# A change to a kernel

A Trainium2 kernel in Tile. Each change is traced through the code before it is run; then its result is given, and at the end why.

## The inputs

From the reference program:

~~~python
D_MODEL = 1024
BATCH = 1
SEQ = 512
DEPTH = 1
DEC_BATCH = 1
DEC_SEQ = 1024
PAST_LEN = 128
D_FF = 2816
MIX_WIDTH = D_MODEL
RG_WIDTH = D_MODEL // 4
RG_HEADS = 4
RG_BW = RG_WIDTH // RG_HEADS
RG_C = 8.0
CONV_W = 4
CONV_LEFT = 2
ATT_HEADS = 4
HEAD_DIM = D_MODEL // 16
ATT_WIDTH = ATT_HEADS * 2 * HEAD_DIM
F_WIDTH = MIX_WIDTH - RG_WIDTH - ATT_WIDTH
F_GROUPS = 4
F_GW = F_WIDTH // F_GROUPS
Q_BLOCK = 128
SPLITS = [RG_WIDTH, 2 * RG_WIDTH, 2 * RG_WIDTH + ATT_WIDTH, 2 * RG_WIDTH + 2 * ATT_WIDTH, 2 * RG_WIDTH + 3 * ATT_WIDTH]
V_OFF = 2 * RG_WIDTH + 2 * ATT_WIDTH
IN_WIDTH = 2 * RG_WIDTH + 3 * ATT_WIDTH + F_WIDTH
ALPHA = (2.0 * DEPTH) ** 0.25
BETA = (8.0 * DEPTH) ** -0.25
LN_EPS = 1e-5
NORM_EPS = 1e-5
kernel_name = 'hymba_rglru_diffattn_fnet_macaron_encoder'
~~~

The reference program's inputs, by name, type and shape:

~~~text
x_prompt: float32 [1, 512, 1024]
x_sample: float32 [1, 1024, 1024]
ln_g: float32 [1, 3, 1024]
ln_b: float32 [1, 3, 1024]
ffn1_wg: float32 [1, 1024, 2816]
ffn1_wu: float32 [1, 1024, 2816]
ffn1_wd: float32 [1, 2816, 1024]
ffn2_wg: float32 [1, 1024, 2816]
ffn2_wu: float32 [1, 1024, 2816]
ffn2_wd: float32 [1, 2816, 1024]
w_in: float32 [1, 1024, 2304]
conv_w: float32 [1, 4, 256]
conv_b: float32 [1, 256]
rg_wa: float32 [1, 2, 4, 64, 64]
rg_ba: float32 [1, 2, 256]
rg_wx: float32 [1, 2, 4, 64, 64]
rg_bx: float32 [1, 2, 256]
rg_lambda: float32 [1, 2, 256]
lambda_qk: float32 [1, 4, 64]
subln_g: float32 [1, 128]
w_out: float32 [1, 1024, 1024]
~~~

## The kernel

This version passes the check below. Parts that the changes do not touch are left out, as marked.

~~~python
# ... lines 1 to 6 stand in the diff
import concourse.tile as tile
from concourse import mybir
from concourse.bass_utils import run_bass_kernel_spmd
from concourse.masks import make_identity
dt = mybir.dt
F32, F32R, F16, BF16 = dt.float32, dt.float32r, dt.float16, dt.bfloat16
# ... lines 13 to 15 left out
DRAM = bass.MemoryType.DRAM
P = 128
D = 1024
KD = D // P
FF = 2816
CH = 512
SEQS = (512, 1024)
RG, HEADS, HD = 256, 4, 64
ATT = HEADS * 2 * HD
# ... lines 25 to 28 left out
OFF_Q, OFF_K, OFF_V, OFF_F = 2 * RG, 2 * RG + ATT, 2 * RG + 2 * ATT, 2 * RG + 3 * ATT
PASSES = ((0, 0), (0, 1), (1, 0))
DIST0 = 896
NCH, TPC = 3, CH // P
QC = 256
EARLY, LATE = 3, 2
# ... lines 35 to 41 left out
BATCH = 4
POOLED = lambda t: t % 2 == 0
# ... lines 44 to 52 stand in the diff
HALF = ROWS // 2
HT = HALF // 2 * P
UNITS = 5
# ... lines 56 to 63 stand in the diff
def run(steps):
    for _ in steps:
        pass
class Steps:
    def __init__(self, *parts):
        self.parts, self.done = chain(*parts), 0
# ... lines 70 to 74 left out
def along(steps, others, share):
    for n, _ in enumerate(steps):
        while others.done < int(share(n)):
            next(others, None)
    run(others)
class Kernel:
# ... lines 81 to 86 stand in the diff
        return self.ps.tile([P] + shape, F32, tag=tag, name=tag, bufs=self.banks[tag])
    @contextmanager
# ... lines 89 to 95 stand in the diff
    def split(self, hi, lo, src):
        self.nc.scalar.copy(hi, src)
        self.nc.vector.tensor_sub(lo, src, f32(hi))
    def mm3(self, out, lhs, rhs, first, last, onto=False):
        for n, (l, r) in enumerate(PASSES):
# ... lines 101 to 107 stand in the diff
        return w
    def transposed(self, xt, col, x):
        ps = self.psum("big", [KD, P])
# ... lines 111 to 139 stand in the diff
            ts = range(t0, min(t0 + BATCH, part.stop))
            n = len(ts)
            st = self.tiny("st", [3, TPC])[:, :, :n]
            mean, var, rs = (st[:, i] for i in range(3))
            if sums.shape[2] > 1:
                nc.vector.tensor_reduce(mean, sums[:, t0:t0 + n], axis=mybir.AxisListType.X, op=ALU.add)
                nc.vector.tensor_scalar(mean, mean, -1.0 / D, None, op0=ALU.mult)
            else:
                nc.vector.tensor_scalar(mean, sums[:, t0:t0 + n, 0], -1.0 / D, None, op0=ALU.mult)
            for t in ts:
                k = t - t0
                nc.scalar.activation(self.slot("b", [D], BF16), rows[t], AF.Square, bias=mean[:, k:k + 1],
                                     accum_out=var[:, k:k + 1])
            nc.vector.tensor_scalar(var, var, 1.0 / D, EPS / ALPHA ** 2, op0=ALU.mult, op1=ALU.add)
# ... lines 154 to 218 stand in the diff
        sums = self.consts.tile([P, 2, HALF, 1], F32, name=f"sums{n}")
        def load(p):
            ws = []
            for w in (wg, wu):
                raw = self.slot("w", [KD, PAIR])
                nc.sync.dma_start(raw, w[:, p * PAIR:(p + 1) * PAIR].rearrange("(k p) f -> p k f", p=P))
                ws.append(raw)
            return ws
        def load_down(p):
# ... lines 228 to 241 stand in the diff
                if k == 0:
                    x = s.a12
# ... lines 244 to 253 stand in the diff
                    nc.vector.tensor_sub(x, s.a12, s.s2)
                elif k == 5:
                    x = s.s2
                    nc.vector.tensor_sub(x, s.a11, s.a21)
                else:
                    x = s.a22
                w = self.slot("a", [2, h, P], F32R)
                self.split(w[:, 0], w[:, 1], x)
                return w
        def quarter():
            return self.slot("t", [HT])
        def product(ps, w, k, onto=False):
# ... lines 266 to 299 stand in the diff
                nc.scalar.activation(g, x, AF.Silu)
                got[i, j] = g
            else:
                g = got[i, j]
# ... lines 304 to 307 left out
        def down(got, ws, t, last):
            j, sl = t // 3, slice(t % 3 * P, (t % 3 + 1) * P)
            pd = self.psum("big", [D])
            for dh in range(2):
                cols = slice(dh * CH, (dh + 1) * CH)
                for i in range(2):
                    self.mm3(pd[:, cols], lambda l: got[i, j][:, l, sl], lambda r: ws[i][:, r, cols], i == 0, i == 1)
# ... lines 315 to 326 stand in the diff
                    w, k = todo.pop(0)
# ... lines 328 to 384 stand in the diff
        w_in = self.ins["w_in"][0]
        def block(off, out):
            made = []
            def prepare():
                made.append(self.weights(w_in[:, off:off + P].rearrange("(k p) f -> p k f", p=P)))
            def chunk(c):
                xt, w = xts[c](), made[0]
                ps = self.psum("big", [CH])
                for k in range(KD):
                    self.mm3(ps, lambda l: w[:, l, k, :], lambda r: xt[r][:, k, :], k == 0, k == KD - 1)
                q, c0 = CHUNKS[c]
                out(q, slice(c0, c0 + CH), ps)
# ... lines 397 to 410 stand in the diff
                else:
                    self.split(e[0], e[1], ps)
                for l in range(2):
                    nc.sync.dma_start(f32(self.scr["qk", q, h, j])[l, :, sl], f32(e[l]))
                self.projected.append((h, j, q, sl))
            return out
        def values(j):
# ... lines 418 to 421 left out
            def chunk(c):
                xt = xts[c]()
                q, c0 = CHUNKS[c]
                for t in range(TPC):
                    ps = self.psum("big", [2 * P])
# ... lines 427 to 433 stand in the diff
        blocks = [block(o + j * P, plain(n, j)) for n, o in (("rx", 0), ("rg", RG)) for j in range(2)]
        blocks += [block(OFF_F + j * P, plain("f", j)) for j in range(2)]
        blocks += [values(j) for j in range(2)]
# ... lines 437 to 442 stand in the diff
                if n == EARLY - 1 and c + 1 < NCH:
                    xts[c + 1]()
                chunk(c)
                yield
        for prepare, chunk in blocks[EARLY:-LATE]:
# ... lines 448 to 451 left out
        for prepare, _ in blocks[-LATE:]:
# ... lines 453 to 457 left out
    def rglru_consts(self):
        nc, ins, c = self.nc, self.ins, self.consts
# ... lines 460 to 471 left out
        l4, z, e, s2, poly = v[:, 5], v[:, 0], v[:, 1], v[:, 2], v[:, 3]
# ... lines 473 to 485 left out
        nc.vector.scalar_tensor_tensor(z, poly, 2.0, z, op0=ALU.mult, op1=ALU.add)
        self.cl = c.tile([P, 2, 2, 2], F32, name="cl")
        for j in range(2):
# ... lines 489 to 495 stand in the diff
            for hf in range(2):
                for d in range(2):
                    s = slice(hf * HD, (hf + 1) * HD)
                    nc.sync.dma_start(raw[s, d, g, :, s], self.ins[n][0][d, hf::2].rearrange("c i j -> i c j"))
        self.split(gw[0], gw[1], raw)
        return gw
    def rglru(self, q, S, gw):
# ... lines 503 to 518 stand in the diff
            hs = []
# ... lines 520 to 526 stand in the diff
                        nc.scalar.activation(o[:, c * CH:(c + 1) * CH], ps, AF.Sigmoid, bias=self.ba[:, d, g, cb:cb + 1])
# ... lines 528 to 534 stand in the diff
                nc.vector.scalar_tensor_tensor(m, m, 1.0, r, op0=ALU.add, op1=ALU.mult)
                nc.scalar.activation(m, m, AF.Sqrt, scale=SQ_SCALE)
                nc.vector.scalar_tensor_tensor(i, i, SQ_SCALE ** -0.5, xc, op0=ALU.mult, op1=ALU.mult)
                nc.vector.tensor_mul(i, i, m)
                if d == 0:
                    nc.vector.tensor_tensor_scan(m, a, i, 0.0, op0=ALU.mult, op1=ALU.add)
                else:
                    nc.vector.tensor_tensor_scan(m[:, ::-1], a[:, ::-1], i[:, ::-1], 0.0, op0=ALU.mult, op1=ALU.add)
# ... lines 543 to 562 stand in the diff
        self.lam = c.tile([P, 4], F32, name="lam")
        sm, self.nlam, self.subg = self.lam[:, 0:2], self.lam[:, 2:3], self.lam[:, 3:4]
        nc.vector.tensor_reduce(sm, lq[:, 0::2, :], axis=mybir.AxisListType.X, op=ALU.add)
        nc.scalar.activation(sm, sm, AF.Exp)
        nc.vector.tensor_sub(self.nlam, sm[:, 1:2], sm[:, 0:1])
        nc.vector.tensor_scalar_add(self.nlam, self.nlam, -LAM_INIT)
        nc.sync.dma_start(self.subg, self.ins["subln_g"][0][:, None])
# ... lines 570 to 576 stand in the diff
    def attention(self, blocks, dist, others):
        nc = self.nc
        JQ = QC // P
        def ready(q, h):
            if q == 1 and h > 0:
                return (1, KD - 1, 0) in self.mixed
            return len(self.projected) >= (2 * NCH * (h + 1) if q == 0 and h < HEADS - 1 else 2 * NCH * (HEADS - 1) + 2)
        def load(q, h):
            while not ready(q, h):
                next(others)
            S = SEQS[q]
            if S > CH:
# ... lines 589 to 595 stand in the diff
                nc.sync.dma_start(f32(qs[s]), f32(self.scr["qk", q, h, 0])[i].rearrange("(c p) s -> p c s", p=HD))
                yield
                for hl in range(2):
                    nc.sync.dma_start(f32(kd[s, hl]), f32(self.scr["qk", q, h, 1])[hl].rearrange("(c p) s -> p c s", p=HD))
                    yield
            nc.sync.dma_start(vv, self.scr["v", q][:, :, h * P:(h + 1) * P].rearrange("t p e -> p t e"))
        packs, chunks, pairs = {}, {}, []
        def scores(q, h, qb):
            S = SEQS[q]
            slope = 2.0 ** (-2 * (h + 1))
            qs, kd, _ = packs[q, h]
            j = qb % JQ
            if j == 0:
                zz = self.tiny("zz", [JQ, 2])
# ... lines 610 to 618 stand in the diff
            for c in range(2):
                ps = self.psum("big", [S]) if S > CH else both[:, c]
                for kc in range(S // CH):
# ... lines 622 to 631 left out
        def weigh(q, h, qb, sb, mx):
            NB, j = SEQS[q] // P, qb % JQ
            chunk = chunks[q, h, qb // JQ]
# ... lines 635 to 641 stand in the diff
                    chunk[1] = pairs[0][:, qb // JQ % 2]
            wt = chunk[1]
# ... lines 644 to 646 left out
            ps = self.psum("big", [NB, P])
# ... lines 648 to 651 left out
        def values(q, h, qc):
            NB = SEQS[q] // P
            zz, wt = chunks.pop((q, h, qc))
            vv = packs[q, h][2]
# ... lines 656 to 662 stand in the diff
            ms = self.tiny("ms", [2, JQ])
            nc.vector.scalar_tensor_tensor(ms[:, 0], zz[:, :, 0], EPS, zz[:, :, 0], op0=ALU.mult, op1=ALU.mult)
            yield
# ... lines 666 to 670 left out
            yield
            pb = self.psum("mm", [QC])
# ... lines 673 to 679 stand in the diff
        heads = list(dict.fromkeys((q, h) for q, h, _ in blocks))
        loads = [load(*head) for head in heads]
        run(loads[0])
        yield
        ahead, tails = [], []
        for n, block in enumerate(blocks):
# ... lines 686 to 699 left out
            yield
        for tail in tails:
            run(tail)
# ... lines 703 to 712 stand in the diff
            pieces = [(0, fp)]
            if H > N:
# ... lines 715 to 721 stand in the diff
            return fs
        ahead = folded(0)
        yield
# ... lines 725 to 730 left out
        for cb in range(2):
            fs, ab = ahead, abs_[cb]
            if cb == 0:
                ahead = folded(1)
            for t in range(0, S // P, 2):
                ps = self.psum("big", [2, 2 * P])
                for i in range(2):
# ... lines 738 to 744 stand in the diff
        def table():
            if order:
                tabs.append(self.slot("r", [2, 2, N], F32R))
                nc.sync.dma_start(f32(tabs[-1]), f32(self.scr["dft", q])[order.pop(0)])
        table()
        for tiles, sl, mirror in parts:
# ... lines 751 to 755 left out
            for t in tiles:
                table()
                tab = tabs.pop(0)
                for cs in range(2):
                    for cb in range(2):
                        self.mm3(pss[cb][:, cs if mirror else 0], lambda l: abs_[cb][l][:, t, cs * P:(cs + 1) * P],
                                 lambda r: tab[:, cs, r], t == tiles[0] and cs == 0 and (mirror or cb == 0),
# ... lines 763 to 769 stand in the diff
                    for i, to in enumerate((sl, mirror)):
                        self.split(ys[cb][0][:, to], ys[cb][1][:, to], c[:, i])
# ... lines 772 to 779 left out
    def out_proj(self, c, src, accs, beside=None):
        nc = self.nc
        w_out = self.ins["w_out"][0]
        q, c0 = CHUNKS[c]
        if beside:
# ... lines 785 to 792 stand in the diff
        for e in (0, 1, 6, 7, 2, 3, 4, 5):
            parts = range(c0, c0 + CH, QC) if 2 <= e < 6 else (c0,)
            while not all((q, e, s) in self.mixed for s in parts):
                yield
            nc.sync.dma_start(f32(yt[e]), f32(self.scr["y", q, e])[:, :, c0:c0 + CH].rearrange("a p s -> p a s"))
# ... lines 798 to 804 stand in the diff
            for t in range(TPC):
                ps = self.psum("mm", [2 * P])
# ... lines 807 to 813 stand in the diff
                nc.vector.scalar_tensor_tensor(x, ps, 1.0 / ALPHA, x, op0=ALU.mult, op1=ALU.add,
                                               accum_out=self.sums[:, c, t, dq:dq + 1])
                if beside:
                    nc.sync.dma_start(beside[t][:, sl], x)
                yield
    def run(self):
        tc, nc, ins = self.tc, self.nc, self.ins
        with ExitStack() as ctx:
            self.consts = c = ctx.enter_context(tc.tile_pool(name="consts", bufs=1))
            self.small = ctx.enter_context(tc.tile_pool(name="small", bufs=4))
            dram = ctx.enter_context(tc.tile_pool(name="dram", bufs=1, space=DRAM))
# ... lines 825 to 830 stand in the diff
            nc.vector.memset(self.ones, 1.0)
            self.sums = c.tile([P, NCH, TPC, 4], F32, name="sums")
            self.scr, self.projected, self.mixed = {}, [], {}
            for q, S in enumerate(SEQS):
                for n in ("rx", "rg", "f"):
                    self.scr[n, q] = dram.tile([2, P, S], F32, name=f"{n}_{q}")
# ... lines 837 to 850 left out
            def tables():
                yield
                pieces = [(self.scr["chan", q].rearrange("a p n -> p a n"), ins["chan"][q].rearrange("a p n -> p a n"))
                          for q in range(2)]
                pieces += [(self.scr["dft", q][t, :, cs], ins[f"dft{q}"][t, :, cs])
                           for q in range(2) for t in range(ins[f"dft{q}"].shape[0]) for cs in range(2)]
                for n, (to, table) in enumerate(pieces):
                    b = self.slot("b", [2, FN], F32R)
                    nc.gpsimd.dma_start(b, table)
# ... lines 860 to 902 stand in the diff
    return b.astype(np.uint32).view(np.float32)
# ... lines 904 to 915 left out
    for q, S in enumerate(SEQS):
        t = []
        for tiles, sl, _ in fourier_parts(S):
# ... lines 919 to 933 left out
    arrays, ins = {}, {}
# ... lines 935 to 937 left out
        ins[name] = nc.dram_tensor(f"in_{name}", a.shape, dt.from_np(a.dtype), kind="ExternalInput").ap()
    outs = [nc.dram_tensor(f"out_{i}", (1, S, D), F32, kind="ExternalOutput").ap() for i, S in enumerate(SEQS)]
# ... lines 940 to 943 left out
~~~

## The check

Each version is built for the chip and then run in the instruction-level simulator with its race detector on. The run must end, and the outputs must be finite and agree with the reference within bounds. A version can fail by a data race, a semaphore race, a deadlock, NaN or inf, wrong values, a read of memory that it has not written, or a refusal by the build. The simulator fills memory that was never written with NaN and refuses most reads of bytes that still belong to an earlier tile. Tile gives a tile its slot at its first write; tiles of one tag take their slots in the order in which the code first writes them, while other ready work may be reordered; a deadlock over slots is found when the kernel is built. The race detector takes semaphore waits and drains, with what follows from them, as order. Queue order serves between TensorE's matmuls and transposes, except in the row-tile case below; on another engine it does not order a compute instruction's write after an earlier compute instruction's read, whatever the distance. It also counts as data races, when nothing orders them, two engines on one PSUM bank and 32-partition quadrant, reads included; two matmuls from different row tiles of one tiling mode into one bank and quadrant; and two Pool instructions in which different Q7 cores both read or both write the same 16 partitions, the cores being counted from each operand's start partition. A wait on an engine's compute instruction covers its earlier compute instructions. Most reads of SBUF or PSUM bytes last written under another tensor's name are refused, padding included.

## Change 1, to the kernel above

~~~diff
--- before.py
+++ after.py
@@ -1,6 +1,6 @@
 import math
 from contextlib import ExitStack, contextmanager
-from itertools import chain, islice
+from itertools import chain, cycle, islice
 import numpy as np
 import concourse.bacc as bacc
 import concourse.bass as bass
@@ -44,9 +44,10 @@
 MIXER = lambda nc, q, qb: nc.vector
 LOOK = (2, 3)
 CHUNKS = ((0, 0), (1, 0), (1, CH))
-SLOTS = {"xt": 6, "w": 5}
-MIXER_SLOTS = {"a": 14, "r": 2, "b": 3}
-FFN_SLOTS = {"a": 12, "b": 3, "t": 8, "h": 5}
+SLOTS = {"xt": 6, "w": 5, "x": 6, "p": 2, "a": 5, "b": 2, "d": 2}
+TURNS, TURNS_LATE = "axaxapaxaxapx", "apaxaapax"
+MIXER_SLOTS = {"r": 2, "m": 4}
+FFN_SLOTS = {"t": 6, "h": 5}
 MIXER_BANKS = {"big": 3, "mm": 2}
 FFN_BANKS = {"up": 4, "big": 2}
 ROWS = sum(SEQS) // P
@@ -56,8 +57,9 @@
 PAIR = 2 * P
 NP = FF // PAIR
 SEVEN = range(7)
+STAGE = 2
 PREP = 3
-SCRATCH = 4096
+SCRATCH = 2048
 SQ_SCALE = 2.0 ** 64
 def f32(ap):
     return ap.bitcast(F32)
@@ -81,6 +83,10 @@
     def __init__(self, tc, ins, outs):
         self.tc, self.nc, self.ins, self.outs = tc, tc.nc, ins, outs
     def slot(self, tag, shape, dtype=F32):
+        if tag == "any":
+            tag = next(self.turns)
+        elif tag == "any_b":
+            tag = next(self.turns_b)
         pool, bufs = (self.shared, SLOTS) if tag in SLOTS else (self.pool, self.slots)
         return pool.tile([P] + shape, dtype, tag=tag, name=tag, bufs=bufs[tag])
     def psum(self, tag, shape):
@@ -89,7 +95,7 @@
     def phase(self, name, slots, banks):
         with self.tc.tile_pool(name=name, bufs=1, reuse_waits="tile") as self.pool, \
                 self.tc.tile_pool(name=f"{name}_ps", bufs=1, space=PSUM, reuse_waits="tile") as self.ps:
-            self.slots, self.banks = slots, banks
+            self.slots, self.banks, self.raw = slots, banks, "r" if "r" in slots else "a"
             yield
     def tiny(self, tag, shape):
         return self.small.tile([P] + shape, F32, tag=tag, name=tag)
@@ -101,7 +107,7 @@
             self.nc.tensor.matmul(out, lhs(l), rhs(r), start=first and n == 0, stop=last and n == 2, skip_group_check=onto)
     def weights(self, src):
         _, a, b = src.shape
-        raw = self.slot("r", [a, b])
+        raw = self.slot(self.raw, [a, b])
         self.nc.sync.dma_start(raw, src)
         w = self.slot("w", [2, a, b], F32R)
         self.split(w[:, 0], w[:, 1], raw)
@@ -111,29 +117,45 @@
         for k in range(KD):
             self.nc.tensor.transpose(ps[:, k, :], x[:, k * P:(k + 1) * P], self.ident)
         self.split(xt[0][:, :, col:col + P], xt[1][:, :, col:col + P], ps)
-    def load_rows(self, src):
+    def load_rows(self, src, tag):
         xs = []
         for row in src:
-            x = self.slot("a", [D])
+            x = self.slot(tag, [D])
             self.nc.sync.dma_start(x, row)
             xs.append(x)
         return xs
-    def columns(self, rows, ready=lambda: None, after=lambda: None):
+    def columns(self, rows):
         made = []
         def get():
             if not made:
-                ready()
                 made.append([self.slot("xt", [KD, CH], F32R) for _ in range(2)])
                 for t, x in enumerate(rows()):
                     self.transposed(made[0], t * P, x)
-                after()
             return made[0]
         return get
-    def ln_params(self, i):
-        p = self.slot("w", [2, D])
-        for j, n in enumerate(("ln_g", "ln_b")):
-            self.nc.sync.dma_start(p[:, j, :], self.ins[n][0][i:i + 1, :].to_broadcast([P, D]))
-        return p
+    def columns_to(self, rows, to):
+        for t, row in enumerate(rows):
+            x, = self.load_rows([row], "p")
+            yield
+            xt = [self.slot("a", [KD, P], F32R) for _ in range(2)]
+            self.transposed(xt, 0, x)
+            for l in range(2):
+                self.nc.sync.dma_start(f32(to[l])[:, :, t * P:(t + 1) * P], f32(xt[l]))
+            yield
+    def columns_from(self, src):
+        made = []
+        def get():
+            if not made:
+                made.append([self.slot("xt", [KD, CH], F32R) for _ in range(2)])
+                for x, l in zip(made[0], src):
+                    self.nc.sync.dma_start(f32(x), f32(l))
+            return made[0]
+        return get
+    def ln_params(self, i, tag):
+        ps = [self.slot(tag, [D]) for _ in range(2)]
+        for p, n in zip(ps, ("ln_g", "ln_b")):
+            self.nc.sync.dma_start(p, self.ins[n][0][i:i + 1, :].to_broadcast([P, D]))
+        return ps
     def layer_norm(self, rows, sums, params, dst=None, part=range(TPC)):
         nc = self.nc
         for t0 in part[::BATCH]:
@@ -154,65 +176,75 @@
             nc.gpsimd.tensor_tensor(rs, var, self.mhalf[:, :n], op=ALU.pow)
             for t in ts:
                 a, k = rows[t], t - t0
-                nc.vector.scalar_tensor_tensor(a, a, mean[:, k:k + 1], params[:, 0, :], op0=ALU.add, op1=ALU.mult)
+                nc.vector.scalar_tensor_tensor(a, a, mean[:, k:k + 1], params[0], op0=ALU.add, op1=ALU.mult)
             for t in ts:
                 a, k = rows[t], t - t0
                 if POOLED(t):
                     nc.scalar.activation(a, a, AF.Identity, scale=rs[:, k:k + 1])
-                    nc.gpsimd.tensor_add(a, a, params[:, 1, :])
+                    nc.gpsimd.tensor_add(a, a, params[1])
                 else:
-                    nc.vector.scalar_tensor_tensor(a, a, rs[:, k:k + 1], params[:, 1, :], op0=ALU.mult, op1=ALU.add)
+                    nc.vector.scalar_tensor_tensor(a, a, rs[:, k:k + 1], params[1], op0=ALU.mult, op1=ALU.add)
                 if dst is not None:
                     STORE(nc, t).dma_start(dst[t], a)
-    def turned(self, rows):
-        fs = []
-        for x in rows:
-            ps = self.psum("big", [KD, P])
-            for k in range(KD):
-                self.nc.tensor.transpose(ps[:, k, :], x[:, k * P:(k + 1) * P], self.ident)
-            f = self.slot("a", [KD, P])
-            self.nc.scalar.copy(f, ps)
-            fs.append(f)
-        return fs
-    def seven(self, turned):
+    def seven(self, rows, store, order, add):
         nc = self.nc
+        h = KD // 2
+        for n, r in order:
+            x, y = rows(r)
+            xa, xb, ya, yb = x[:, :CH], x[:, CH:], y[:, :CH], y[:, CH:]
+            if n == 2:
+                add.tensor_tensor(xa, ya, xa, op=ALU.subtract)
+            elif n == 3:
+                add.tensor_tensor(xa, yb, xa, op=ALU.subtract)
+            elif n == 5:
+                add.tensor_tensor(ya, yb, ya, op=ALU.subtract)
+            elif n == 6:
+                add.tensor_tensor(xb, xb, xa, op=ALU.subtract)
+            v = (xb, xa, xa, xa, yb, ya, xb)[n]
+            ps = self.psum("big", [KD, P])[:, :h]
+            for k in range(h):
+                nc.tensor.transpose(ps[:, k, :], v[:, k * P:(k + 1) * P], self.ident)
+            store(n, r, ps)
+            yield
+    def operands(self):
         xt = [self.slot("xt", [UNITS, 2, HT], F32R) for _ in range(6)]
         h = KD // 2
-        def store(n, r, x):
+        def pieces(n):
             done = 0
             while done < h:
                 u = n * h + done
                 m = min(h - done, UNITS - u % UNITS)
-                to = xt[u // UNITS][:, u % UNITS:u % UNITS + m, :, r * P:(r + 1) * P]
-                self.split(to[:, :, 0], to[:, :, 1], x[:, done:done + m])
+                yield done, done + m, xt[u // UNITS][:, u % UNITS:u % UNITS + m]
                 done += m
+        def store(n, r, ps):
+            for k0, k1, to in pieces(n):
+                to = to[:, :, :, r * P:(r + 1) * P]
+                self.split(to[:, :, 0], to[:, :, 1], ps[:, k0:k1])
         def operand(n, k):
             u = n * h + k
             return xt[u // UNITS][:, u % UNITS]
-        def steps():
-            t1s, t2s = [], []
-            for n in SEVEN:
-                for r, (f, g) in enumerate(turned):
-                    b11, b21, b12, b22 = f[:, :h], f[:, h:], g[:, :h], g[:, h:]
-                    if n in (0, 1, 4):
-                        store(n, r, (b21, b11, None, None, b22)[n])
-                        continue
-                    if n == 2:
-                        nc.vector.tensor_sub(b11, b12, b11)
-                        x = b11
-                    elif n == 3:
-                        nc.vector.tensor_sub(b11, b22, b11)
-                        x = b11
-                    elif n == 5:
-                        nc.vector.tensor_sub(b12, b22, b12)
-                        x = b12
-                    else:
-                        nc.vector.tensor_sub(b21, b21, b11)
-                        x = b21
-                    store(n, r, x)
-                yield
-        return operand, steps()
-    def ffn(self, n, which, src, dst, first=None, beside=iter(()), meanwhile=iter(())):
+        return pieces, store, operand
+    def operands_to(self, rows, scr, order):
+        def store(n, r, ps):
+            e = self.slot("a", [KD // 2, 2, P], F32R)
+            self.split(e[:, :, 0], e[:, :, 1], ps)
+            self.nc.sync.dma_start(f32(scr[n])[:, :, :, r * P:(r + 1) * P], f32(e))
+        return self.seven(rows, store, order, self.nc.vector)
+    def operands_from(self, scr):
+        pieces, _, operand = self.operands()
+        for n in SEVEN:
+            for k0, k1, to in pieces(n):
+                self.nc.sync.dma_start(f32(to), f32(scr[n])[:, k0:k1])
+        return operand
+    def pairs(self, src):
+        held = {}
+        def get(r):
+            if r not in held:
+                held.clear()
+                held[r] = self.load_rows([src[r], src[r + HALF // 2]], "p")
+            return held[r]
+        return get
+    def ffn(self, n, which, src, dst, scr, first=False, beside=iter(()), staged=iter(()), meanwhile=iter(())):
         nc = self.nc
         h = KD // 2
         wg, wu, wd = (self.ins[f"ffn{n}_{w}"][0] for w in ("wg", "wu", "wd"))
@@ -228,14 +260,16 @@
             out = []
             for i in range(2):
                 f0 = p * PAIR + i * P
-                raw = self.slot("a", [D])
-                nc.sync.dma_start(raw, wd[f0:f0 + P, :])
                 w = self.slot("w", [2, D], F32R)
-                self.split(w[:, 0], w[:, 1], raw)
+                for c0 in range(0, D, CH):
+                    raw = self.slot("d", [CH])
+                    nc.sync.dma_start(raw, wd[f0:f0 + P, c0:c0 + CH])
+                    self.split(w[:, 0, c0:c0 + CH], w[:, 1, c0:c0 + CH], raw)
                 out.append(w)
             return out
         class Weights:
-            def __init__(s, raw):
+            def __init__(s, raw, room=None):
+                s.room = room or (lambda: self.slot("b", [h, P]))
                 s.a11, s.a21 = raw[:, :h, :P], raw[:, :h, P:]
                 s.a12, s.a22 = raw[:, h:, :P], raw[:, h:, P:]
             def made(s, k):
@@ -244,10 +278,10 @@
                 elif k == 1:
                     x = s.a11
                 elif k == 2:
-                    x = s.s1 = self.slot("b", [h, P])
+                    x = s.s1 = s.room()
                     nc.vector.tensor_add(x, s.a21, s.a22)
                 elif k == 3:
-                    x = s.s2 = self.slot("b", [h, P])
+                    x = s.s2 = s.room()
                     nc.vector.tensor_sub(x, s.s1, s.a11)
                 elif k == 4:
                     x = s.s1
@@ -266,34 +300,41 @@
             for c in range(h):
                 x = operand(k, c)
                 self.mm3(ps, lambda l: w[:, l, c, :], lambda r: x[:, r], not onto and c == 0, c == h - 1, onto)
-        def up(p, m, w, got, between):
+        def up(m, w, got, between):
             b = self.psum("up", [CH])[:, :HT]
             product(b, w(), 0)
+            yield
             a = self.psum("up", [CH])[:, :HT]
             product(a, w(), 1)
             s = quarter()
             nc.scalar.copy(s, a)
             nc.vector.tensor_add(s, s, b)
             out(m, got, 0, 0, s)
+            yield
             c = self.psum("up", [CH])[:, :HT]
             product(c, w(), 2)
             p5 = quarter()
             nc.scalar.copy(p5, c)
             between()
+            yield
             product(a, w(), 3, True)
             s = quarter()
             nc.scalar.copy(s, a)
+            yield
             product(c, w(), 4, True)
             nc.vector.tensor_add(s, s, c)
             out(m, got, 0, 1, s)
             between()
+            yield
             product(a, w(), 5, True)
             nc.scalar.copy(s2 := quarter(), a)
             nc.vector.tensor_add(s2, s2, p5)
             out(m, got, 1, 1, s2)
             between()
+            yield
             product(a, w(), 6, True)
             out(m, got, 1, 0, a)
+            yield
         def out(m, got, i, j, x):
             if m == 0:
                 g = x if (i, j) != (1, 0) else quarter()
@@ -315,12 +356,11 @@
             acc = {"accum_out": sums[:, half, t, :]} if last else {}
             nc.vector.scalar_tensor_tensor(accs[t], pd, 0.5 / ALPHA, accs[t], op0=ALU.mult, op1=ALU.add, **acc)
         def norm(half, accs, parts):
-            params = self.ln_params(which)
+            params = self.ln_params(which, "p")
             for part in parts:
                 self.layer_norm(accs, sums[:, half], params, dst[half * HALF:(half + 1) * HALF], part)
                 yield
-        def prepared(ws):
-            todo = [(w, k) for w in ws for k in SEVEN]
+        def prepared(todo):
             made = []
             def get():
                 while todo and len(made) <= PREP:
@@ -328,57 +368,71 @@
                     made.append(w.made(k))
                 return made.pop(0)
             return get
+        ready = iter(())
         if first:
-            operand = first
-            accs = self.load_rows(src[:HALF])
+            rows = self.load_rows(src[:HALF], "x")
+            raws = load(0)
+            _, store, operand = self.operands()
+            ready = self.seven(lambda r: rows[r::3], store, [(k, r) for k in SEVEN for r in range(3)], nc.gpsimd)
+            run(islice(ready, 6))
         else:
             raws = load(0)
-            accs = self.load_rows(src[:HALF])
-            operand, steps = self.seven([self.turned(accs[r::3]) for r in range(3)])
-            run(steps)
-        norms = iter(())
+            operand = self.operands_from(scr[0])
+        staging = self.operands_to(self.pairs(src[HALF:]), scr[1], [(k, r) for r in range(3) for k in SEVEN])
+        norms = accs = None
         for half in range(2):
-            if first or half:
-                raws = load(0)
             tiles = []
             for p in range(NP):
-                w = prepared([Weights(r) for r in raws])
                 got = {}
+                rooms = [[], []]
+                if not p:
+                    both = [self.slot("p", [2, h, P]) for _ in raws]
+                    rooms = [[iter((b[:, 0], b[:, 1])).__next__] for b in both]
+                left = [Weights(r, *room) for r, room in zip(raws, rooms)]
                 def between():
                     if tiles:
                         tiles.pop(0)()
-                    else:
+                    elif norms:
                         next(norms, None)
-                up(p, 0, w, got, between)
-                if p + 1 < NP:
-                    raws = load(p + 1)
-                if half and p == 0:
-                    run(norms)
-                    accs = self.load_rows(src[HALF:])
-                ws = load_down(p)
-                up(p, 1, w, got, between)
-                while tiles:
-                    between()
-                next(beside, None)
-                tiles = [lambda got=got, ws=ws, t=t, last=p == NP - 1: down(got, ws, t, last) for t in range(HALF)]
-            if half == 0:
-                fs = [self.turned(self.load_rows(src[HALF:][r::3])) for r in range(3)]
-                operand, steps = self.seven(fs)
-                next(steps)
-                next(steps)
-                for _ in steps:
-                    if tiles:
-                        tiles.pop(0)()
+                    if STAGE <= p:
+                        next(staging, None)
+                if p:
+                    w = prepared([(x, k) for x in left for k in SEVEN])
+                    products = chain(*(up(m, w, got, between) for m in range(2)))
+                else:
+                    w = prepared([(x, k) for k in SEVEN for x in left])
+                    products = chain.from_iterable(zip(up(0, w, got, between), up(1, w, got, between)))
+                for i, _ in enumerate(products):
+                    if not p and i % 2:
+                        run(islice(ready, 3))
+                    if i == len(SEVEN) - 1:
+                        if p + 1 < NP:
+                            raws = load(p + 1)
+                        ws = load_down(p)
                 while tiles:
                     tiles.pop(0)()
+                if p == 0:
+                    if norms:
+                        run(norms)
+                    accs = self.load_rows(src[half * HALF:(half + 1) * HALF], "x")
+                next(beside, None)
+                order = range(HALF) if p < NP - 1 else (3, 0, 1, 2, 4, 5)
+                tiles = [lambda got=got, ws=ws, t=t, last=p == NP - 1: down(got, ws, t, last) for t in order]
+            run(staging)
+            if half == 0:
+                raws = load(0)
+                operand = self.operands_from(scr[1])
+                for tile in tiles:
+                    tile()
                 norms = norm(0, accs, [range(0, 3), range(3, 6)])
+                staging = staged
             else:
                 run(beside)
-                params = norm(1, accs, [range(t, t + 1) for t in range(HALF)])
+                norms = norm(1, accs, [range(t, t + 1) for t in order])
                 for tile in tiles:
                     next(meanwhile, None)
                     tile()
-                    next(params)
+                    next(norms)
                 run(meanwhile)
     def project(self, xts):
         nc = self.nc
@@ -397,14 +451,14 @@
             return prepare, chunk
         def plain(name, j):
             def out(q, sl, ps):
-                e = self.slot("b", [CH])
+                e = self.slot("any_b", [CH])
                 nc.scalar.copy(e, ps)
                 nc.sync.dma_start(self.scr[name, q][j, :, sl], e)
             return out
         def queries_or_keys(h, j):
             sc = HD ** -0.5 * 2.0 ** (2 * (h + 1))
             def out(q, sl, ps):
-                e = [self.slot("b", [CH], F32R) for _ in range(2)]
+                e = [self.slot("any_b", [CH], F32R) for _ in range(2)]
                 if j == 0:
                     nc.scalar.mul(e[0], ps, sc)
                     nc.vector.scalar_tensor_tensor(e[1], ps, sc, f32(e[0]), op0=ALU.mult, op1=ALU.subtract)
@@ -427,7 +481,7 @@
                     for k in range(KD):
                         self.mm3(ps, lambda l: xt[l][:, k, t * P:(t + 1) * P], lambda r: made[k // 4][:, r, k % 4, :],
                                  k == 0, k == KD - 1)
-                    e = self.slot("b", [2 * P])
+                    e = self.slot("any_b", [2 * P])
                     nc.scalar.copy(e, ps)
                     nc.sync.dma_start(self.scr["v", q][c0 // P + t, :, j * 2 * P:(j + 1) * 2 * P], e)
             return prepare, chunk
@@ -437,6 +491,7 @@
         blocks += [block(o + h * P, queries_or_keys(h, j)) for h in range(HEADS) for j, o in enumerate((OFF_Q, OFF_K))]
         for prepare, _ in blocks[:EARLY]:
             prepare()
+            yield
         for c in range(NCH):
             xts[c]()
             for n, (_, chunk) in enumerate(blocks[:EARLY]):
@@ -489,7 +544,7 @@
             nc.vector.tensor_scalar(self.cl[:, j].rearrange("p a b -> p (a b)"), z, (-8.0, 8.0)[j], None, op0=ALU.mult)
     def rglru_gates(self):
         nc = self.nc
-        gw = [self.slot("a", [2, 2, 2, P], F32R) for _ in range(2)]
+        gw = [self.slot("m", [2, 2, 2, P], F32R) for _ in range(2)]
         raw = self.slot("r", [2, 2, 2, P])
         nc.vector.memset(raw, 0.0)
         for g, n in enumerate(("rg_wa", "rg_wx")):
@@ -503,16 +558,16 @@
         nc = self.nc
         nch = S // CH
         for cb in range(2):
-            rx = self.slot("a", [S])
+            rx = self.slot("any", [S])
             nc.sync.dma_start(rx, self.scr["rx", q][cb])
-            xc = self.slot("a", [S])
+            xc = self.slot("any", [S])
             nc.vector.tensor_scalar(xc, rx, self.cw[:, 2, cb:cb + 1], self.cb[:, cb:cb + 1], op0=ALU.mult, op1=ALU.add)
             for j, o in ((0, -2), (1, -1), (3, 1)):
                 d, s = slice(max(0, -o), S - max(0, o)), slice(max(0, o), S + min(0, o))
                 nc.vector.scalar_tensor_tensor(xc[:, d], rx[:, s], self.cw[:, j, cb:cb + 1], xc[:, d], op0=ALU.mult, op1=ALU.add)
             xs = []
             for c in range(nch):
-                x = self.slot("a", [2, CH], F32R)
+                x = self.slot("any", [2, CH], F32R)
                 self.split(x[:, 0], x[:, 1], xc[:, c * CH:(c + 1) * CH])
                 xs.append(x)
             yield
@@ -520,7 +575,7 @@
             for d in range(2):
                 gates = []
                 for g in range(2):
-                    o = self.slot("a", [S])
+                    o = self.slot("any", [S])
                     for c in range(nch):
                         ps = self.psum("mm", [CH])
                         self.mm3(ps, lambda l: gw[l][:, d, g, cb, :], lambda r: xs[c][:, r], True, True)
@@ -528,7 +583,7 @@
                     gates.append(o)
                     yield
                 r, i = gates
-                a, m = self.slot("a", [S]), self.slot("a", [S])
+                a, m = self.slot("any", [S]), self.slot("any", [S])
                 nc.scalar.activation(a, r, AF.Exp, scale=self.cl[:, 0, d, cb:cb + 1])
                 nc.scalar.activation(r, r, AF.Tanh, scale=self.cl[:, 1, d, cb:cb + 1])
                 nc.vector.tensor_mul(m, a, a)
@@ -543,20 +598,20 @@
                 hs.append(m)
                 yield
             nc.vector.tensor_add(hs[0], hs[0], hs[1])
-            g = self.slot("a", [S])
+            g = self.slot("any", [S])
             nc.sync.dma_start(g, self.scr["rg", q][cb])
             nc.scalar.activation(g, g, AF.Gelu_apprx_tanh)
             nc.vector.tensor_mul(g, g, hs[0])
             for c in range(nch):
                 sl = slice(c * CH, (c + 1) * CH)
-                y = self.slot("a", [2, CH], F32R)
+                y = self.slot("any", [2, CH], F32R)
                 self.split(y[:, 0], y[:, 1], g[:, sl])
                 nc.sync.dma_start(f32(self.scr["y", q, cb])[:, :, sl].rearrange("a p s -> p a s"), f32(y))
                 self.mixed[q, cb, c * CH] = 1
             yield
     def attention_consts(self):
         nc, c = self.nc, self.consts
-        lq = self.slot("b", [4, HD])
+        lq = self.slot("any_b", [4, HD])
         nc.sync.dma_start(lq.rearrange("p a b -> p (a b)"),
                           self.ins["lambda_qk"][0].rearrange("a b -> (a b)")[None, :].to_broadcast([P, 4 * HD]))
         nc.vector.tensor_mul(lq[:, 0::2, :], lq[:, 0::2, :], lq[:, 1::2, :])
@@ -570,7 +625,7 @@
         nc.vector.tensor_scalar(self.subg, self.subg, 1.0 - LAM_INIT, None, op0=ALU.mult)
     def distances(self):
         nc = self.nc
-        t, d = (self.slot("a", [DIST0 + SEQS[1]], F16) for _ in range(2))
+        t, d = (self.slot("m", [DIST0 + SEQS[1]], F16) for _ in range(2))
         nc.gpsimd.iota(t, pattern=[[-1, DIST0 + SEQS[1]]], base=DIST0, channel_multiplier=1, allow_small_or_imprecise_dtypes=True)
         nc.vector.scalar_tensor_tensor(d, t, -1.0, t, op0=ALU.mult, op1=ALU.min)
         return d
@@ -589,7 +644,7 @@
                 qv, kd = self.slot("xt", [4, S], F32R), self.slot("xt", [2, 2, S], F32R)
                 qs, vv = qv[:, 0:2], f32(qv[:, 2]).rearrange("p (b e) -> p b e", e=P)
             else:
-                qs, kd, vv = self.slot("a", [2, S], F32R), self.slot("w", [2, 2, S], F32R), self.slot("a", [S // P, P])
+                qs, kd, vv = self.slot("any", [2, S], F32R), self.slot("w", [2, 2, S], F32R), self.slot("any", [S // P, P])
             packs[q, h] = qs, kd, vv
             for i in range(2):
                 s = slice(i * HD, (i + 1) * HD)
@@ -610,9 +665,9 @@
                 chunks[q, h, qb // JQ] = [zz, None]
             zz = chunks[q, h, qb // JQ][0]
             if S > CH:
-                sb = [self.slot("a", [S]) for _ in range(2)]
+                sb = [self.slot("any", [S]) for _ in range(2)]
             else:
-                sb = self.slot("a", [2, S])
+                sb = self.slot("any", [2, S])
                 sb = [sb[:, c] for c in range(2)]
                 both = self.psum("big", [2, S])
             mx = self.tiny("mx", [4])
@@ -635,7 +690,7 @@
             zz = chunk[0]
             if j == 0:
                 if NB * QC == D:
-                    chunk[1] = self.slot("a", [NB, QC])
+                    chunk[1] = self.slot("any", [NB, QC])
                 else:
                     if qb % (2 * JQ) == 0:
                         pairs[:] = [self.slot("xt", [2, NB, QC])]
@@ -656,7 +711,7 @@
             po = self.psum("mm", [QC])
             for kb in range(NB):
                 nc.tensor.matmul(po, vv[:, kb, :], wt[:, kb, :], start=kb == 0, stop=kb == NB - 1)
-            o = self.slot("b", [2, QC])
+            o = self.slot("any_b", [2, QC])
             o, sq = o[:, 0], o[:, 1]
             nc.scalar.copy(o, po)
             nc.scalar.square(sq, po)
@@ -673,7 +728,7 @@
             for j in range(JQ):
                 nc.tensor.transpose(pb[:, j * P:(j + 1) * P], ms[:, 1, j:j + 1].to_broadcast([P, P]), self.ident)
             nc.vector.scalar_tensor_tensor(o, o, self.subg, pb, op0=ALU.mult, op1=ALU.mult)
-            y = self.slot("b", [2, QC], F32R)
+            y = self.slot("any_b", [2, QC], F32R)
             self.split(y[:, 0], y[:, 1], o)
             nc.sync.dma_start(f32(self.scr["y", q, 2 + h])[:, :, qc * QC:(qc + 1) * QC].rearrange("a p s -> p a s"), f32(y))
             self.mixed[q, 2 + h, qc * QC] = 1
@@ -703,10 +758,10 @@
     def fnet(self, q, S):
         nc = self.nc
         H, N = S // 2, FN
-        ct = self.slot("a", [2, 2 * P], F32R)
+        ct = self.slot("any", [2, 2 * P], F32R)
         nc.sync.dma_start(f32(ct), f32(self.scr["chan", q]).rearrange("a p n -> p a n"))
         def folded(cb):
-            f, fp = self.slot("a", [S]), self.slot("a", [S])
+            f, fp = self.slot("any", [S]), self.slot("any", [S])
             nc.sync.dma_start(f, self.scr["f", q][cb])
             nc.vector.tensor_add(fp[:, :H], f[:, :H], f[:, H:])
             nc.vector.tensor_sub(fp[:, H:], f[:, :H], f[:, H:])
@@ -715,7 +770,7 @@
                 nc.vector.tensor_add(f[:, :N], fp[:, :N], fp[:, N:H])
                 nc.vector.tensor_sub(fp[:, N:H], fp[:, :N], fp[:, N:H])
                 pieces = [(0, f[:, :N]), (N, fp[:, N:])]
-            fs = self.slot("w" if S > CH else "a", [2, S], F32R)
+            fs = self.slot("w" if S > CH else "any", [2, S], F32R)
             for at, x in pieces:
                 sl = slice(at, at + x.shape[1])
                 self.split(fs[:, 0, sl], fs[:, 1, sl], x)
@@ -738,7 +793,7 @@
                     self.mm3(ps[:, i, :], lambda l: fs[:, l, (t + i) * P:(t + i + 1) * P], lambda r: ct[:, r, :], True, True)
                 self.split(ab[0][:, t:t + 2], ab[1][:, t:t + 2], ps)
                 yield
-        ys = [[self.slot("a", [S], F32R) for _ in range(2)] for _ in range(2)]
+        ys = [[self.slot("any", [S], F32R) for _ in range(2)] for _ in range(2)]
         parts = fourier_parts(S)
         order = [t for tiles, _, _ in parts for t in tiles]
         tabs = []
@@ -763,7 +818,7 @@
                                  t == tiles[-1] and cs == 1 and (mirror or cb == 1))
             for cb in range(2):
                 if mirror:
-                    c = self.slot("b", [2, N])
+                    c = self.slot("any_b", [2, N])
                     nc.scalar.copy(c[:, 1], pss[cb][:, 0])
                     nc.vector.tensor_add(c[:, 0], c[:, 1], pss[cb][:, 1])
                     nc.vector.tensor_sub(c[:, 1], c[:, 1], pss[cb][:, 1])
@@ -785,8 +840,6 @@
             pairs = [self.slot("w", [2, 2, CH], F32R) for _ in range(2)]
             four = self.slot("xt", [KD // 2, 2, CH], F32R)
             yt = [p[:, i] for p in pairs for i in range(2)] + [four[:, i] for i in range(4)]
-        elif c == NCH - 1:
-            yt = [self.slot("a", [2, CH], F32R) for _ in range(KD)]
         else:
             yts = [self.slot("xt", [KD // 2, 2, CH], F32R) for _ in range(2)]
             yt = [y[:, i] for y in yts for i in range(4)]
@@ -798,7 +851,8 @@
             if e % 2:
                 yield
         if not beside:
-            accs += self.load_rows(src)
+            accs += self.load_rows(src, "x")
+            self.turns = cycle(TURNS_LATE)
         for dq in range(4):
             sl = slice(dq * 2 * P, (dq + 1) * 2 * P)
             ws = [self.weights(w_out[i * CH:(i + 1) * CH, sl].rearrange("(k p) f -> p k f", p=P)) for i in range(2)]
@@ -807,7 +861,7 @@
                 for e in range(KD):
                     self.mm3(ps, lambda l: yt[e][:, l, t * P:(t + 1) * P], lambda r: ws[e // 4][:, r, e % 4, :], e == 0, e == KD - 1)
                 if beside:
-                    x = self.slot("b", [2 * P])
+                    x = self.slot("any_b", [2 * P])
                     nc.sync.dma_start(x, src[t][:, sl])
                 else:
                     x = accs[t][:, sl]
@@ -825,6 +879,7 @@
             self.shared = ctx.enter_context(tc.tile_pool(name="shared", bufs=1))
             self.ident = c.tile([P, P], F32, name="ident")
             make_identity(nc, self.ident)
+            self.turns_b = cycle("bd")
             self.mhalf = c.tile([P, 4], F32, name="mhalf")
             nc.vector.memset(self.mhalf, -0.5)
             self.ones = c.tile([P, 1], F32, name="ones")
@@ -860,43 +915,50 @@
                     nc.sync.dma_start(f32(to), f32(b))
                     if n % 2:
                         yield
-            xts = [self.columns(lambda c=c: self.load_rows(chunk(x1, c))) for c in range(NCH)]
+            scr = [[[dram.tile([P, KD // 2, 2, HT], F32R, name=f"ops{n}{i}{k}") for k in SEVEN] for i in range(2)] for n in range(2)]
+            cols = [dram.tile([P, KD, CH], F32R, name=f"cols{l}") for l in range(2)]
+            xts = [self.columns_from(cols)] + [self.columns(lambda c=c: self.load_rows(chunk(x1, c), "x")) for c in range(1, NCH)]
+            project = self.project(xts)
             def begun():
                 xts[0]()
                 yield
+                for _ in islice(project, EARLY):
+                    yield
             with self.phase("ffn1", FFN_SLOTS, FFN_BANKS):
-                self.ffn(1, 0, xs, x1, beside=tables(), meanwhile=begun())
+                self.ffn(1, 0, xs, x1, scr[0], True, tables(), self.columns_to(chunk(x1, 0), cols), begun())
             with self.phase("mixer", MIXER_SLOTS, MIXER_BANKS):
-                first = self.mixer(xts, x1, x2, x1p, chunk)
+                self.mixer(project, x1, x2, x1p, chunk, scr[1][0])
             with self.phase("ffn2", FFN_SLOTS, FFN_BANKS):
-                self.ffn(2, 2, x2, outs, first=first)
-    def mixer(self, xts, x1, x2, x1p, chunk):
+                self.ffn(2, 2, x2, outs, scr[1])
+    def mixer(self, project, x1, x2, x1p, chunk, scr):
+        self.turns = cycle(TURNS)
         self.rglru_consts()
         self.attention_consts()
         gw = self.rglru_gates()
         recurrent = Steps(*(self.rglru(q, S, gw) for q, S in enumerate(SEQS)))
-        project = self.project(xts)
         run(islice(project, 10))
         dist = self.distances()
         along(islice(project, FIRST - 10), recurrent, RPACE)
         blocks = [[(q, h, b) for h in range(HEADS) for b in range(S // P)] for q, S in enumerate(SEQS)]
         accs = [[] for _ in range(NCH)]
+        def norm(c, rows):
+            params = self.ln_params(1, "x")
+            self.layer_norm(rows, self.sums[:, c], params, chunk(x2, c))
+        def first_norm():
+            norm(0, self.load_rows(x1p, "x"))
+            yield
+        order = [(k, r) for r in range(3) for k in SEVEN]
+        staging = self.operands_to(self.pairs(x2[:HALF]), scr, order)
         others = Steps(project, self.fnet(0, SEQS[0]), self.fnet(1, SEQS[1]),
-                       self.out_proj(0, chunk(x1, 0), None, beside=x1p), self.out_proj(1, chunk(x1, 1), accs[1]))
+                       self.out_proj(0, chunk(x1, 0), None, beside=x1p), first_norm(),
+                       self.out_proj(1, chunk(x1, 1), accs[1]))
         along(self.attention(blocks[0] + blocks[1], dist, others), others, PACE)
-        accs[0] += self.load_rows(x1p)
-        params = self.ln_params(1)
-        for c in range(2):
-            self.layer_norm(accs[c], self.sums[:, c], params, chunk(x2, c))
-        rows = accs[0] + accs[1]
-        operand, steps = self.seven([self.turned(rows[r:HALF:3]) for r in range(3)])
-        last = self.out_proj(2, chunk(x1, 2), accs[2])
-        for n, _ in enumerate(last):
-            if n >= 4:
-                next(steps, None)
-        run(steps)
-        self.layer_norm(accs[2], self.sums[:, 2], params, chunk(x2, 2))
-        return operand
+        norm(1, accs[1])
+        run(islice(staging, len(SEVEN)))
+        for _ in self.out_proj(2, chunk(x1, 2), accs[2]):
+            next(staging, None)
+        run(staging)
+        norm(2, accs[2])
 def _r12(x):
     b = np.asarray(x, np.float32).view(np.uint32).astype(np.uint64)
     b = (b + 0x7FF + ((b >> 12) & 1)) & 0xFFFFF000
~~~

### Trace

1. Hunks in order.
- `cycle` is imported. `SLOTS` gains `x` 6, `p` 2, `a` 5, `b` 2, `d` 2. `MIXER_SLOTS` becomes `r` 2, `m` 4, and `FFN_SLOTS` becomes `t` 6, `h` 5. `SCRATCH` is halved.
- `slot` maps `any` and `any_b` through cycles. `phase` sets `self.raw`.
- `load_rows` takes a tag. `columns_to` and `columns_from` pass chunk 0 through DRAM tiles `cols`.
- `ln_params` gives two `[D]` tiles.
- `seven` combines rows before the transpose. `operands_to` and `operands_from` use DRAM `ops…`.
- `ffn`: halves of down-weights in `d`, `up` becomes a generator, pass 0 interleaves gate and up, `staging` is added.
- Mixer: `any` tags, `first_norm`, staging for the second FFN.

2. Space, in bytes per partition. xt 6×16384=98304, w 5×8192=40960, x 6×4096=24576, p 8192, a 20480, b 4096, d 4096: 200704. Mixer: r 8192 + m 4×4096=16384, in all 24576. FFN: t 6×1536=9216, and h 5×3072=15360 if `h` is `[2, HT]`: 24576 as well. Total 225280. With 229376 active and `SCRATCH` 2048 reserved, at most 2048 remain. Visible constants with 32-byte rounding: ident 512, sums 192, two FFN sums 128, mhalf/ones/cl/lam 128; small tags st 256, zz 128, mx 128, ms 128. That is 1600. Some constants of `rglru_consts` and the setting of the limit stand in left-out lines, so at most about 450 bytes must hold `cw`, `cb`, `ba` and `v`. Likely enough, but not provable.

3. PSUM. FFN: up 4 banks + big 2×2 = 8. Mixer: 3×2+2 = 8. `[KD, P])[:, :h]` is one bank of a two-bank tile. `store` may split one psum tile in two pieces (n=1: units 4 and 5..7), so ScalarE can copy piece two while VectorE subtracts piece one in the same bank. Tile serializes two engines on one bank within a tensor. Closed.

4. Values of `seven`. x is row r, y row r+3; xa=b11, xb=b21, ya=b12, yb=b22. n=2: `ya-xa`; n=3: `yb-xa` on the new xa; n=5: `yb-ya`; n=6: `xb-xa`. The removed code has b12-b11, b22-b11, b22-b12, b21-b11 in the same order, and transposing commutes with subtraction. n=0 and n=1 read xb and xa before they change. GpSimd works only on SBUF operands, each core on its own partitions: legal.

5. Readiness in the first FFN. Six steps give n=0,1 for r=0..2. The 14 interleaved products run `ready` by three at odd i: n=2 at i=1, n=3 at i=3, n=6 at i=9. Product 2 is at i=4, product 6 at i=12. Each operand is traced before its reader. Rows in `x` are destroyed in place, but `accs` is loaded again at the end of p=0 with all six x tiles finished. Closed.

6. Interleaved `up`: PSUM `up`. b0, b1, then a0 (b0 dies at `tensor_add(s, s, b)`), a1 (b1 dies), c0, c1: four live at most. Four banks suffice. Tag `t`: after product 0/1 the pair dies in `out`; then two p5, two s; then two s2 beside two p5; about four live against six. In the sequential passes four `got` plus one gives five. Lines 304 to 307 are left out; one more would still fit.

7. Tag `a` in the FFN. `prepared` leaves three made tiles after each pop. Staging adds one `e`, or `columns_to` adds two: five of five. Tag `b` from p=1: s1 and s2 of one weight die at k=4 and k=5 before the next weight's k=2. `tables` takes `b` only after all fourteen have been made. Closed.

8. Tag `p` in half 1, p=0. Is there a cycle? `both` gets its slots when k=2 is made, at the second and third get. The first `between` follows the fifth get and calls `norms`, whose `ln_params(which, "p")` needs two slots. Items 8 to 11 still use both rooms. Those splits need `a` slots, freed by products, which need `up` banks and DRAM-fed operands; nothing there waits on the norm, whose rows reload only after `run(norms)`. Ready work may pass the blocked DMA, so the rooms free up. Closed.

9. Tag `w`. At i=6 of a sequential pass: one raw and two old down weights live, two new raws make five; the new down weights wait for raws or old `ws`, released by the later products and tiles, which need no new `w`. At the end of the first FFN, `ws` 2 + three early `prepare` = 5. Closed.

10. DRAM bytes. `ops` tile n gets three writes at r*P covering 384 columns, all before `run(staging)` ends, then is read whole. `scr[0][0]` is never read. `cols` gets four column blocks and is then read by `columns_from`. `columns_to` reads x1 rows 0..3, normed in half 1 p=0 while staging starts at p=2. Second FFN: staged rows 0..5 of x2 come from `first_norm` and `norm(1, …)`, both emitted before `run(islice(staging, 7))`. Closed. `project` yields three times during prepares, consumed by `islice(project, EARLY)`; the later `islice(project, 10)` therefore keeps its meaning.

11. `any` in the recurrent block. S=512 makes 13 calls, the cycle's length: a is rx, xs, i0, m0, i1, m1, where rx dies early; at most four live of five; p holds a0 then g. S=1024 makes 15; with the shift of two, p holds xs[1] and i1 together: two of two. Closed.

12. `first_norm` takes four row tiles and two parameters from `x`, all six slots, in the middle of attention. Held then: score tiles `sb`, about one x per block, up to three blocks ahead. They are released by `weigh`, which needs `big` (three tiles) but no x. Could blocked later scores hold all `big` tiles? A block has one tile outside x in most turns, so each stalled block holds about one `big`; two or three stalled blocks would be needed before the last `weigh`. The loop at lines 686 to 699 is left out, so the distance cannot be fixed. No cycle follows from the printed lines.

13. After `out_proj(1)` loads four rows, two x remain, and `TURNS_LATE` has x twice in nine, beside a five and p two.

14. `any_b`: o and y alternate over b 2 and d 2. Two open tails whose o fall on one tag, with y on it too, would block; tails are worked off in left-out lines. Consecutive allocations alternate tags, which makes that unlikely. It stays the second slot risk.

15. End of mixer: `norm(1, accs[1])` holds 4+2 x; `out_proj(2)` then loads four, and `yt` takes two `xt` tiles of 16384. `norm(2)` takes two again. The last pass's tile order (3,0,1,2,4,5) agrees between `tiles` and `norm(1, accs, [...])`. Closed.

16. Weighing. Values, order and DRAM coverage close. Ranked risks: a slot cycle around `first_norm` or `any_b`, then the space margin of step 2. None follows from the printed lines. The riskiest new access is `ln_params(which, "p")` against the rooms, closed by splits at k=4 and k=5 that do not need the norm. The forecast is a pass.

Verdict before the run: it passes the check (chance of passing: 66 in 100).

### Result

The version passed the check. It also gave the right result on a Trainium2 chip.

## Why change 1 passed

A near version read memory that it had not written, or went out of bounds:

~~~text
RuntimeError: Attempt to read data for sbuf tensor xt_202 (id: 20) accessed memory that's uninitialized
~~~

From that version to this one:

~~~diff
--- before.py
+++ after.py
@@ -402,5 +402,5 @@
                 else:
                     w = prepared([(x, k) for k in SEVEN for x in left])
-                    products = chain(*zip(up(0, w, got, between), up(1, w, got, between)))
+                    products = chain.from_iterable(zip(up(0, w, got, between), up(1, w, got, between)))
                 for i, _ in enumerate(products):
                     if not p and i % 2:
~~~

The easiest place to break was the first pass of the first FFN, whose operands are still being written while its products are emitted. `run(islice(ready, 6))` writes only n=0 and n=1. The loop must write the rest, three steps after each odd i: n=2 at i=1, n=3 at i=3, n=4 at i=5, n=5 at i=7, n=6 at i=9. Product k of both weights is emitted when item i=2k is drawn, so every operand from n=1 on is written with a whole pair between it and its reader, and n=0 is written before the loop.

That holds because `chain.from_iterable(zip(...))` draws one pair at a time. The near version's `chain(*zip(...))` unpacks the whole zip before the loop body runs once. All fourteen products are then emitted with n=2 to n=6 unwritten, so Tile has no earlier write for those reads to wait on. Its message names an `xt` tile, the tag of `operands()`, as uninitialized; the message does not name the reading matmul, but this line is the only difference between the two versions, and only in this pass does `ready` still hold operands to write.

Later passes and the second FFN leave `ready` empty, so they do not depend on this. The rule, that unpacking runs a generator to its end at once, is Python's.

The trace in hindsight. Step 5 decided it: its counts, "n=2 at i=1, n=3 at i=3, n=6 at i=9" against products at i=4 and i=12, recount correctly. It took for granted that the products are drawn lazily and quoted no line for that; step 16 named the `p` slots as the riskiest access instead.



The pass settles, for these shapes, the space margin of step 2 and the slot cycles weighed in steps 12 to 14: the version was built and ran. Steps 2, 6, 12 and 14 rested partly on left-out lines, and step 12's tile counts on a guess.

To carry over. When emission is turned into generators interleaved with a loop that writes their operands, check that nothing unpacks the generator (such as `*zip(...)`) before the loop, then count each operand's write against the item that reads it.
